# A change to a kernel

A Trainium2 kernel in Tile. Each change is traced through the code before it is run; then its result is given, and at the end why.

## The inputs

From the reference program:

~~~python
D_MODEL = 1024
BATCH = 1
SEQ = 1024
DEPTH = 1
PLE_DIM = 256
N_BRANCH = 4
BRANCH_W = D_MODEL // N_BRANCH
N_IN_BLOCKS = 10
CONV_A_WIDTH = 3
ATT_HEADS = 4
ATT_HEAD_DIM = BRANCH_W // ATT_HEADS
DSW_GROUPS = ((128, 1), (512, 4), (2048, 16))
SGU_CHUNK = 128
SGU_GROUPS = 4
CONF_KERNEL = 31
FFN_HIDDEN = -(-8 * D_MODEL // (3 * 256)) * 256
EPS = 1e-6
kernel_name = 'hybrid_parallel_gated_mixers'
_first_inputs = setup_inputs
_narrow_inputs = setup_inputs
~~~

The reference program's inputs, by name, type and shape:

~~~text
x: float32 [1, 1024, 1024]
p: float32 [1, 1, 1024, 256]
g_mix: float32 [1, 1024]
w_in: float32 [1, 1024, 2560]
conv_a: float32 [1, 3, 256]
sgu_ln_g: float32 [1, 256]
sgu_ln_b: float32 [1, 256]
sgu_w: float32 [1, 4, 128, 128]
sgu_b: float32 [1, 4, 128]
conf_dw: float32 [1, 31, 256]
conf_ln_g: float32 [1, 256]
conf_ln_b: float32 [1, 256]
w_branch: float32 [1, 4, 256, 1024]
w_merge_gate: float32 [1, 4, 1024, 1024]
w_out: float32 [1, 1024, 1024]
g_ffn: float32 [1, 1024]
w_ffn_in: float32 [1, 1024, 5632]
w_ffn_out: float32 [1, 2816, 1024]
g_ple: float32 [1, 1024]
w_ple_gate: float32 [1, 1024, 1024]
w_ple_proj: float32 [1, 256, 1024]
g_final: float32 [1024]
~~~

## The kernel

This version passes the check below.

~~~python
import math
from contextlib import ExitStack
import concourse.bass as bass
import concourse.tile as tile
from concourse import mybir
from concourse._compat import with_exitstack
F32 = mybir.dt.float32
F32R = mybir.dt.float32r
AF = mybir.ActivationFunctionType
ALU = mybir.AluOpType
P = 128
S = 1024
D = 1024
KD = D // P
NB = S // P
HID = 2816
NJ = HID // P
CA = 3
CK = 31
EPS = 1e-6
NEG = 3.0e38
CHUNKS = (2, 4, 4, 4, 4, 4)
V_GMIX, V_GFFN, V_GPLE, V_GFIN = 0, 8, 16, 24
V_CA = 32
V_CK = V_CA + 2 * CA
V_LNG = V_CK + 2 * CK
V_LNB = V_LNG + 2
V_END = V_LNB + 2
@with_exitstack
def mixers_kernel(ctx, tc, xT, pT, vec, mask, sgu_ln, sgu_wT, sgu_b, w_in, w_gate, w_br, w_out,
                  w_fi, w_fo, w_pg, w_pp, outT):
    nc = tc.nc
    const = ctx.enter_context(tc.tile_pool(name="const", bufs=1))
    xp = ctx.enter_context(tc.tile_pool(name="xp", bufs=16))
    wp = ctx.enter_context(tc.tile_pool(name="wp", bufs=2))
    gp = ctx.enter_context(tc.tile_pool(name="gp", bufs=1))
    sm = ctx.enter_context(tc.tile_pool(name="sm", bufs=4))
    psg = ctx.enter_context(tc.tile_pool(name="psg", bufs=3, space=bass.MemoryType.PSUM))
    psa = ctx.enter_context(tc.tile_pool(name="psa", bufs=2, space=bass.MemoryType.PSUM))
    SLOTS = {"T": 5, "sg": 2, "M": 8, "Y0": 4, "Y1": 8, "Y2": 4, "rs": 1}
    def T(name, dt=F32, w=S, tag="T"):
        return gp.tile([P, w], dt, tag=tag, name=name, padded_shape=[P, S], bufs=SLOTS[tag])
    def G(name):
        return psg.tile([P, S], F32, tag="g", name=name)
    def A(name):
        return psa.tile([P, 512], F32, tag="a", name=name)
    vs = const.tile([P, V_END], F32, name="vs")
    nc.sync.dma_start(vs, vec)
    epst = const.tile([P, 1], F32, name="epst")
    nc.vector.memset(epst, EPS)
    onesf = const.tile([P, P], F32, name="onesf")
    nc.vector.memset(onesf, 1.0)
    onesr = const.tile([P, P], F32R, name="onesr")
    nc.vector.tensor_copy(onesr, onesf)
    ident = const.tile([P, P], F32, name="ident")
    nc.gpsimd.affine_select(ident, onesf, pattern=[[-1, P]], compare_op=ALU.is_equal, fill=0.0,
                            base=0, channel_multiplier=1)
    def load_w(name, ap, n=S):
        out = []
        piece = min(n, 512)
        for c in range(0, n, piece):
            raw = wp.tile([P, piece], F32, tag=f"wr{piece}", name=f"{name}r{c}", bufs=2 if piece == 256 else 3)
            nc.sync.dma_start(raw, ap[:, c:c + piece] if len(ap.shape) == 2 else ap)
            hi = wp.tile([P, piece], F32R, tag=f"wh{piece}", name=f"{name}h{c}", bufs=2 if piece == 256 else 3)
            lo = wp.tile([P, piece], F32R, tag=f"wl{piece}", name=f"{name}l{c}", bufs=2 if piece == 256 else 3)
            nc.scalar.copy(hi, raw)
            nc.vector.tensor_sub(lo, raw, hi.bitcast(F32))
            out += [(hi[:, j:j + P], lo[:, j:j + P]) for j in range(0, piece, P)]
        return out
    def mm_k(ps, w, act, first, last, cols=(0, 512)):
        wh, wl = w
        ah, al = act
        n = 512
        for c in cols:
            nc.tensor.matmul(ps[:, c:c + n], wh, ah[:, c:c + n], start=first, stop=False)
        for c in cols:
            nc.tensor.matmul(ps[:, c:c + n], wh, al[:, c:c + n], start=False, stop=False)
        for c in cols:
            nc.tensor.matmul(ps[:, c:c + n], wl, ah[:, c:c + n], start=False, stop=last)
    def gemm(ps, w, acts):
        n = len(acts)
        for k in range(n):
            mm_k(ps, w[k], acts[k], k == 0, k == n - 1)
    class Norm:
        def __init__(self, name, gcol, alloc):
            self.name, self.gcol, self.parts, self.acc, self.alloc = name, gcol, [], None, alloc
        def add(self, k, x):
            g = vs[:, self.gcol + k:self.gcol + k + 1]
            hi, lo = self.alloc(f"{self.name}h{k}", k), self.alloc(f"{self.name}l{k}", k)
            nc.scalar.activation(hi, x, AF.Copy, scale=g)
            nc.vector.scalar_tensor_tensor(lo, x, g, hi.bitcast(F32), ALU.mult, ALU.subtract)
            self.parts.append((hi, lo))
            if self.acc is None:
                self.acc = T(f"{self.name}acc")
                nc.scalar.activation(self.acc, x, AF.Square)
            else:
                sq = T(f"{self.name}sq{k}")
                nc.scalar.activation(sq, x, AF.Square)
                nc.vector.tensor_add(self.acc, self.acc, sq)
        def rstd(self):
            return rsqrt_sum(self.name, self.acc, 1.0 / D, tag="rs")
    def rsqrt_sum(name, acc, scale, w=S, tag="T"):
        hi = T(name + "sh", F32R, w)
        lo = T(name + "sl", F32R, w)
        nc.scalar.copy(hi, acc)
        nc.vector.tensor_sub(lo, acc, hi.bitcast(F32))
        r = T(name + "r", F32, w, tag)
        for c in range(0, w, 512):
            n = min(512, w - c)
            ps = A(name + f"ps{c}")
            nc.tensor.matmul(ps[:, :n], onesr, hi[:, c:c + n], start=True, stop=False)
            nc.tensor.matmul(ps[:, :n], onesr, lo[:, c:c + n], start=False, stop=True)
            nc.scalar.activation(r[:, c:c + n], ps[:, :n], AF.Sqrt, bias=epst, scale=scale)
        nc.vector.reciprocal(r, r)
        return r
    def X(name, k=0):
        return xp.tile([P, S], F32R, tag="x", name=name)
    def Y(name, k):
        return T(name, F32R, S, "Y0" if k < 2 else "Y1" if k < 6 else "Y2")
    n1 = Norm("n1", V_GMIX, X)
    for k in range(KD):
        xt = T(f"x{k}", tag="M")
        nc.sync.dma_start(xt, xT[k * P:(k + 1) * P, :])
        n1.add(k, xt)
    acts = n1.parts
    maskt = T("maskt", tag="M")
    nc.sync.dma_start(maskt, mask)
    def proj_tile(i):
        w = load_w(f"wi{i}", w_in[i])
        ps = G(f"pj{i}")
        gemm(ps, w, acts)
        return ps
    rs = n1.rstd()
    qT, kT, vT = [], [], []
    for ct in range(2):
        for i, lst, nm in ((6 + ct, qT, "q"), (8 + ct, kT, "k")):
            ps = proj_tile(i)
            t = T(f"{nm}{ct}", tag="M")
            if nm == "q":
                nc.vector.scalar_tensor_tensor(t, ps, -(64.0 ** -0.5), rs, ALU.mult, ALU.mult)
            else:
                nc.vector.tensor_mul(t, ps, rs)
            lst.append(t)
    vtok = [T(f"vt{i}", tag="M") for i in range(2)]
    for ct in range(2):
        ps = proj_tile(10 + ct)
        t = T(f"v{ct}")
        nc.vector.tensor_mul(t, ps, rs)
        for half in range(2):
            pa = A(f"vtp{ct}{half}")
            for j in range(4):
                b = half * 4 + j
                nc.tensor.transpose(pa[:, j * P:(j + 1) * P], t[:, b * P:(b + 1) * P], ident)
            nc.scalar.copy(vtok[half].rearrange("p (b c) -> p b c", c=256)[:, :, ct * P:(ct + 1) * P],
                           pa.rearrange("p (b c) -> p b c", c=P))
    yb = [[T(f"yb{ct}{hl}", F32R, S, "Y0") for hl in "hl"] for ct in range(2)]
    prs = [T(f"pr{i}", tag="Y2") for i in range(2)]
    pts = [T(f"pt{i}", tag="Y2") for i in range(2)]
    for b in range(NB):
        L = (b + 1) * P
        osb = sm.tile([P, 256], F32, tag="osb", name=f"osb{b}", bufs=2)
        for h in range(4):
            ct, r0 = h // 2, (h % 2) * 64
            q = qT[ct][r0:r0 + 64, b * P:(b + 1) * P]
            sc = G(f"sc{b}{h}")
            for c in range(0, L, 512):
                n = min(512, L - c)
                nc.tensor.matmul(sc[:, c:c + n], q, kT[ct][r0:r0 + 64, c:c + n], start=True, stop=True)
            pr, pt = prs[h % 2], pts[h % 2]
            nm = sm.tile([P, 1], F32, tag="nm", name=f"nm{b}{h}")
            ls = sm.tile([P, 1], F32, tag="ls", name=f"ls{b}{h}")
            nc.vector.tensor_tensor_reduce(out=pr[:, :L], in0=sc[:, :L], in1=maskt[:, S - L:], scale=1.0,
                                           scalar=NEG, op0=ALU.add, op1=ALU.min, accum_out=nm)
            nc.scalar.activation(pr[:, :L], pr[:, :L], AF.Exp, bias=nm, scale=-1.0, accum_out=ls)
            rl = sm.tile([P, 1], F32, tag="rl", name=f"rl{b}{h}")
            nc.vector.reciprocal(rl, ls)
            for c in range(0, L, 512):
                n = min(512, L - c)
                pa = A(f"ptp{b}{h}{c}")
                for j in range(n // P):
                    nc.tensor.transpose(pa[:, j * P:(j + 1) * P], pr[:, c + j * P:c + (j + 1) * P], ident)
                nc.scalar.copy(pt[:, c:c + n], pa[:, :n])
            po = A(f"po{b}{h}")
            for j in range(b + 1):
                nc.tensor.matmul(po[:, :64], pt[:, j * P:(j + 1) * P],
                                 vtok[j // 4][:, (j % 4) * 256 + h * 64:(j % 4) * 256 + (h + 1) * 64],
                                 start=(j == 0), stop=(j == b))
            nc.vector.tensor_scalar(osb[:, h * 64:(h + 1) * 64], po[:, :64], rl, None, ALU.mult)
        pa = A(f"oT{b}")
        for ct in range(2):
            nc.tensor.transpose(pa[:, ct * P:(ct + 1) * P], osb[:, ct * P:(ct + 1) * P], ident)
        for ct in range(2):
            hi, lo = yb[ct]
            nc.scalar.copy(hi[:, b * P:(b + 1) * P], pa[:, ct * P:(ct + 1) * P])
            nc.vector.tensor_sub(lo[:, b * P:(b + 1) * P], pa[:, ct * P:(ct + 1) * P],
                                 hi[:, b * P:(b + 1) * P].bitcast(F32))
    def parts(name, t, tag):
        if tag == "X":
            hi, lo = X(name + "h"), X(name + "l")
        else:
            hi, lo = T(name + "h", F32R, S, tag), T(name + "l", F32R, S, tag)
        nc.scalar.copy(hi, t)
        nc.vector.tensor_sub(lo, t, hi.bitcast(F32))
        return hi, lo
    def causal_conv(acc, y, col, taps):
        for j in reversed(range(taps)):
            wj = vs[:, col + j:col + j + 1]
            d = taps - 1 - j
            if d == 0:
                nc.vector.tensor_scalar(acc, y, wj, None, ALU.mult)
            else:
                nc.vector.scalar_tensor_tensor(acc[:, d:], y[:, :S - d], wj, acc[:, d:], ALU.mult, ALU.add)
    cv = []
    for ct in range(2):
        ps = proj_tile(18 + ct)
        sg = T(f"cg{ct}")
        nc.vector.tensor_mul(sg, ps, rs)
        nc.scalar.activation(sg, sg, AF.Sigmoid)
        ps = proj_tile(16 + ct)
        y = T(f"cy{ct}", tag="Y1")
        nc.vector.tensor_mul(y, ps, rs)
        nc.vector.tensor_mul(y, y, sg)
        acc = T(f"cacc{ct}", tag="Y1")
        causal_conv(acc, y, V_CK + ct * CK, CK)
        cv.append(acc)
    ya = []
    for ct in range(2):
        ps = proj_tile(2 + ct)
        ac = T(f"ac{ct}", tag="sg")
        nc.vector.tensor_mul(ac, ps, rs)
        ps = proj_tile(4 + ct)
        ax = T(f"ax{ct}", tag="sg")
        nc.vector.tensor_mul(ax, ps, rs)
        nc.vector.tensor_mul(ax, ax, ac)
        causal_conv(ac, ax, V_CA + ct * CA, CA)
        ps = proj_tile(ct)
        nc.vector.tensor_mul(ax, ps, rs)
        nc.vector.tensor_mul(ax, ax, ac)
        ya.append(parts(f"ya{ct}", ax, "Y1"))
    lnb = sm.tile([P, 2, 256], F32, tag="lnb", name="lnb", bufs=1)
    nc.sync.dma_start(lnb, sgu_ln.partition_broadcast(P))
    sgc = T("sgc", F32, 6 * P, "M").rearrange("p (g c) -> p g c", c=P)
    bsg, wst = sgc[:, 0:2, :], sgc[:, 2:6, :]
    for g in range(4):
        nc.sync.dma_start(bsg[(g % 2) * 64:(g % 2) * 64 + 64, g // 2, :], sgu_b[g].partition_broadcast(64))
    nc.sync.dma_start(wst, sgu_wT)
    nc.gpsimd.affine_select(wst, wst, pattern=[[0, 4], [1, P]], compare_op=ALU.is_ge, fill=0.0, base=0,
                            channel_multiplier=-1)
    svt = [T(f"svt{i}", tag="Y1") for i in range(2)]
    for ct in range(2):
        ps = proj_tile(14 + ct)
        t = T(f"sv{ct}")
        nc.vector.tensor_mul(t, ps, rs)
        for half in range(2):
            pa = A(f"svp{ct}{half}")
            for j in range(4):
                b = half * 4 + j
                nc.tensor.transpose(pa[:, j * P:(j + 1) * P], t[:, b * P:(b + 1) * P], ident)
            nc.scalar.copy(svt[half].rearrange("p (b c) -> p b c", c=256)[:, :, ct * P:(ct + 1) * P],
                           pa.rearrange("p (b c) -> p b c", c=P))
    st = sm.tile([P, NB, 6], F32, tag="st", name="st", bufs=1)
    mv = sm.tile([P, NB, 2], F32, tag="mv", name="mv", bufs=1)
    for b in range(NB):
        v = svt[b // 4][:, (b % 4) * 256:(b % 4 + 1) * 256]
        nc.vector.bn_stats(st[:, b, :], v)
        nc.vector.bn_aggr(mv[:, b, :], st[:, b, :])
    sr = sm.tile([P, NB], F32, tag="sr", name="sr", bufs=1)
    nc.scalar.activation(sr, mv[:, :, 1], AF.Sqrt, bias=epst, scale=1.0)
    nc.vector.reciprocal(sr, sr)
    for b in range(NB):
        v = svt[b // 4][:, (b % 4) * 256:(b % 4 + 1) * 256]
        nc.vector.tensor_scalar(v, v, mv[:, b, 0:1], sr[:, b:b + 1], ALU.subtract, ALU.mult)
    for t in svt:
        tv = t.rearrange("p (b c) -> p b c", c=256)
        nc.vector.tensor_mul(tv, tv, lnb[:, 0:1, :].to_broadcast([P, 4, 256]))
        nc.vector.tensor_add(tv, tv, lnb[:, 1:2, :].to_broadcast([P, 4, 256]))
    yc = []
    for ct in range(2):
        ps = proj_tile(12 + ct)
        u = T(f"su{ct}")
        nc.vector.tensor_mul(u, ps, rs)
        mx = G(f"mx{ct}")
        for b in range(NB):
            for g2 in range(2):
                g = 2 * ct + g2
                nc.tensor.matmul(mx[g2 * 64:g2 * 64 + 64, b * P:(b + 1) * P],
                                 svt[b // 4][:, (b % 4) * 256 + g * 64:(b % 4) * 256 + (g + 1) * 64],
                                 wst[:, g, :], start=True, stop=True)
        t = T(f"sy{ct}")
        nc.vector.tensor_add(t.rearrange("p (b c) -> p b c", c=P), mx.rearrange("p (b c) -> p b c", c=P),
                             bsg[:, ct:ct + 1, :].to_broadcast([P, NB, P]))
        nc.vector.tensor_mul(t, t, u)
        yc.append(parts(f"yc{ct}", t, "Y1"))
    mu = G("cmu")
    for c in (0, 512):
        for ct in range(2):
            nc.tensor.matmul(mu[:, c:c + 512], onesf, cv[ct][:, c:c + 512], start=(ct == 0), stop=(ct == 1))
    for ct in range(2):
        nc.vector.scalar_tensor_tensor(cv[ct], mu, -1.0 / 256, cv[ct], ALU.mult, ALU.add)
    sq0, sq1 = T("csq0"), T("csq1")
    nc.scalar.activation(sq0, cv[0], AF.Square)
    nc.scalar.activation(sq1, cv[1], AF.Square)
    nc.vector.tensor_add(sq0, sq0, sq1)
    cr = rsqrt_sum("cln", sq0, 1.0 / 256)
    yd = []
    for ct in range(2):
        nc.vector.tensor_mul(cv[ct], cv[ct], cr)
        t = T(f"cs{ct}")
        nc.scalar.activation(t, cv[ct], AF.Silu, bias=vs[:, V_LNB + ct:V_LNB + ct + 1],
                             scale=vs[:, V_LNG + ct:V_LNG + ct + 1])
        yd.append(parts(f"yd{ct}", t, "Y2"))
    ys = (ya, yb, yc, yd)
    mgs = []
    for m in range(KD):
        mg = T(f"mg{m}", tag="M")
        for n, br in enumerate((0, 2, 1, 3)):
            w = load_w(f"wg{m}{br}", w_gate[br, m])
            ps = G(f"gt{m}{br}")
            gemm(ps, w, acts)
            sg = T(f"sg{m}{br}", tag="sg")
            nc.vector.tensor_mul(sg, ps, rs)
            nc.scalar.activation(sg, sg, AF.Sigmoid)
            pb = G(f"br{m}{br}")
            gemm(pb, load_w(f"wb{m}{br}", w_br[m, :, br * 256:(br + 1) * 256], 256), ys[br])
            if n == 0:
                nc.vector.tensor_mul(mg, sg, pb)
            else:
                nc.vector.tensor_mul(sg, sg, pb)
                nc.vector.tensor_add(mg, mg, sg)
        mgs.append(mg)
    mgs = [parts(f"m{m}", mg, "X") for m, mg in enumerate(mgs)]
    n2 = Norm("n2", V_GFFN, Y)
    x1 = []
    def finish_x(ps, m, norm, res, new=False):
        t = T(f"{norm.name}x{m}", tag="M") if new else res
        nc.vector.tensor_add(t, ps, res)
        norm.add(m, t)
        return t
    for m in range(KD):
        xr = T(f"xr{m}", tag="sg")
        nc.sync.dma_start(xr, xT[m * P:(m + 1) * P, :])
        ps = G(f"wo{m}")
        gemm(ps, load_w(f"wo{m}", w_out[m]), mgs)
        x1.append(finish_x(ps, m, n2, xr, True))
    r2 = n2.rstd()
    n3 = Norm("n3", V_GPLE, Y)
    x2 = []
    j = 0
    for ci, cn in enumerate(CHUNKS):
        fs = []
        k0 = j
        for _ in range(cn):
            pg = G(f"fg{j}")
            gemm(pg, load_w(f"wfg{j}", w_fi[j]), n2.parts)
            t = T(f"ft{j}", tag="sg")
            nc.vector.tensor_mul(t, pg, r2)
            nc.scalar.activation(t, t, AF.Silu)
            pu = G(f"fu{j}")
            gemm(pu, load_w(f"wfu{j}", w_fi[NJ + j]), n2.parts)
            nc.vector.tensor_mul(t, t, pu)
            nc.vector.tensor_mul(t, t, r2)
            fs.append(parts(f"f{j}", t, "X"))
            j += 1
        last = ci == len(CHUNKS) - 1
        per = 4 // cn
        for m0 in range(0, KD, per):
            w = load_w(f"wfo{ci}_{m0}", w_fo[:, m0:m0 + per, k0:k0 + cn, :], 512)
            for mm in range(per):
                m = m0 + mm
                ps = G(f"fo{ci}_{m}")
                gemm(ps, w[mm * cn:(mm + 1) * cn], fs)
                if last:
                    x2.append(finish_x(ps, m, n3, x1[m]))
                else:
                    nc.vector.tensor_add(x1[m], x1[m], ps)
    r3 = n3.rstd()
    def xparts(name, ap):
        t = T(name + "r", tag="sg")
        nc.sync.dma_start(t, ap)
        return parts(name, t, "X")
    pp = [xparts(f"pp{k}", pT[k * P:(k + 1) * P, :]) for k in range(2)]
    wpp = []
    for i in range(2):
        hi, lo = xparts(f"wpp{i}", w_pp[:, i * S:(i + 1) * S])
        wpp += [(hi[:, c:c + P], lo[:, c:c + P]) for c in range(0, S, P)]
    H = S // 2
    for hf in range(2):
        c0 = hf * H
        acc = T(f"oacc{hf}", F32, H)
        for m in range(KD):
            w = load_w(f"wpg{hf}{m}", w_pg[m])
            pg = A(f"pg{hf}{m}")
            po = A(f"pq{hf}{m}")
            for ps, ww, aa in ((pg, w, n3.parts), (po, wpp[2 * m:2 * m + 2], pp)):
                n = len(aa)
                for k in range(n):
                    mm_k(ps, ww[k], [t[:, c0:c0 + H] for t in aa[k]], k == 0, k == n - 1, cols=(0,))
            t = T(f"pt{hf}{m}", F32, H)
            nc.vector.tensor_mul(t, pg, r3[:, c0:c0 + H])
            nc.scalar.activation(t, t, AF.Sigmoid)
            nc.vector.tensor_mul(t, t, po)
            xs = x2[m][:, c0:c0 + H]
            nc.vector.tensor_add(xs, xs, t)
            if m == 0:
                nc.scalar.activation(acc, xs, AF.Square)
            else:
                nc.scalar.activation(t, xs, AF.Square)
                nc.vector.tensor_add(acc, acc, t)
        rf = rsqrt_sum(f"fin{hf}", acc, 1.0 / D, H)
        for m in range(KD):
            xs = x2[m][:, c0:c0 + H]
            nc.vector.scalar_tensor_tensor(xs, xs, vs[:, V_GFIN + m:V_GFIN + m + 1], rf, ALU.mult, ALU.mult)
            (nc.sync if m % 2 else nc.scalar).dma_start(outT[m * P:(m + 1) * P, c0:c0 + H], xs)
def _mask():
    import numpy as np
    i = np.arange(P)[:, None]
    col = np.arange(S)[None, :]
    d = i + P * (NB - 1 - col // P) - col % P
    n = ((d >= 0) & (d <= 128)).astype(np.int64)
    n += (d >= 0) & (d <= 512) & (d % 4 == 0)
    n += (d >= 0) & (d <= 2048) & (d % 16 == 0)
    out = np.full((P, S), NEG, np.float32)
    for c in (1, 2, 3):
        out[n == c] = -math.log(c)
    return out
def _layout(i):
    import numpy as np
    def tiles(w):
        k, m = w.shape
        return np.ascontiguousarray(w.reshape(k // P, P, m // P, P).transpose(2, 1, 0, 3)).reshape(m // P, P, k)
    def cols(v):
        return v.reshape(-1, P).T
    def taps(w):
        return np.concatenate([w[:, c * P:(c + 1) * P].T for c in range(2)], 1)
    a = {k: np.asarray(v) for k, v in i.items()}
    out = {}
    out["xT"] = a["x"][0].T
    out["pT"] = a["p"][0, 0].T
    out["vec"] = np.concatenate([cols(a["g_mix"][0]), cols(a["g_ffn"][0]), cols(a["g_ple"][0]), cols(a["g_final"]),
                                 taps(a["conv_a"][0]), taps(a["conf_dw"][0]),
                                 cols(a["conf_ln_g"][0]), cols(a["conf_ln_b"][0])], 1)
    out["mask"] = _mask()
    out["sgu_ln"] = np.stack([a["sgu_ln_g"][0], a["sgu_ln_b"][0]])
    out["sgu_wT"] = a["sgu_w"][0].transpose(2, 0, 1)
    out["sgu_b"] = a["sgu_b"][0]
    out["w_in"] = tiles(a["w_in"][0])
    out["w_gate"] = np.stack([tiles(w) for w in a["w_merge_gate"][0]])
    wb = a["w_branch"][0].reshape(4, 2, P, KD, P)
    out["w_br"] = wb.transpose(3, 2, 0, 1, 4).reshape(KD, P, S)
    out["w_out"] = tiles(a["w_out"][0])
    out["w_fi"] = tiles(a["w_ffn_in"][0])
    out["w_fo"] = a["w_ffn_out"][0].reshape(NJ, P, KD, P).transpose(1, 2, 0, 3)
    out["w_pg"] = tiles(a["w_ple_gate"][0])
    out["w_pp"] = a["w_ple_proj"][0].reshape(2, P, KD, P).transpose(1, 2, 0, 3).reshape(P, 2 * S)
    return {k: np.ascontiguousarray(v) for k, v in out.items()}
def kernel(**inputs):
    import numpy as np
    import concourse.bacc as bacc
    from concourse.bass_utils import run_bass_kernel_spmd as run
    nc = bacc.Bacc("TRN2", target_bir_lowering=False, num_devices=1, dynamic_dma_scratch_size=1024)
    arrays, args = {}, []
    for name, a in _layout(inputs).items():
        arrays[f"in_{name}"] = a
        args.append(nc.dram_tensor(f"in_{name}", a.shape, mybir.dt.from_np(a.dtype), kind="ExternalInput").ap())
    args.append(nc.dram_tensor("out_0", (D, S), F32, kind="ExternalOutput").ap())
    with tile.TileContext(nc) as tc:
        mixers_kernel(tc, *args)
    r = run(nc, [arrays], core_ids=[0])
    return np.ascontiguousarray(r.results[0]["out_0"].T)[None]
~~~

## The check

Each version is built for the chip and then run in the instruction-level simulator with its race detector on. The run must end, and the outputs must be finite and agree with the reference within bounds. A version can fail by a data race, a semaphore race, a deadlock, NaN or inf, wrong values, a read of memory that it has not written, or a refusal by the build. The simulator fills memory that was never written with NaN and refuses most reads of bytes that still belong to an earlier tile. Tile gives a tile its slot at its first write; tiles of one tag take their slots in the order in which the code first writes them, while other ready work may be reordered; a deadlock over slots is found when the kernel is built.

## Change 1, to the kernel above

~~~diff
--- before.py
+++ after.py
@@ -27,7 +27,7 @@
 V_LNB = V_LNG + 2
 V_END = V_LNB + 2
 @with_exitstack
-def mixers_kernel(ctx, tc, xT, pT, vec, mask, sgu_ln, sgu_wT, sgu_b, w_in, w_gate, w_br, w_out,
+def mixers_kernel(ctx, tc, xT, pT, vec, mask, sgu_ln, sgu_wT, sgu_b, w_in, w_tok, w_gate, w_br, w_out,
                   w_fi, w_fo, w_pg, w_pp, outT):
     nc = tc.nc
     const = ctx.enter_context(tc.tile_pool(name="const", bufs=1))
@@ -35,13 +35,19 @@
     wp = ctx.enter_context(tc.tile_pool(name="wp", bufs=2))
     gp = ctx.enter_context(tc.tile_pool(name="gp", bufs=1))
     sm = ctx.enter_context(tc.tile_pool(name="sm", bufs=4))
-    psg = ctx.enter_context(tc.tile_pool(name="psg", bufs=3, space=bass.MemoryType.PSUM))
+    psg = ctx.enter_context(tc.tile_pool(name="psg", bufs=2, space=bass.MemoryType.PSUM))
     psa = ctx.enter_context(tc.tile_pool(name="psa", bufs=2, space=bass.MemoryType.PSUM))
-    SLOTS = {"T": 5, "sg": 2, "M": 8, "Y0": 4, "Y1": 8, "Y2": 4, "rs": 1}
+    SLOTS = {"T": 4, "sg": 2, "at": 5, "vt": 2, "mk": 1, "sc": 1, "Y0": 4, "YA": 4, "YC": 4, "Y2": 4, "rs": 1}
+    BIG = ("at",) * 5 + ("vt",) * 2 + ("sc",)
     def T(name, dt=F32, w=S, tag="T"):
         return gp.tile([P, w], dt, tag=tag, name=name, padded_shape=[P, S], bufs=SLOTS[tag])
+    def M(name, k):
+        return T(name, tag=BIG[k])
+    turn = {"n": 0, "cycle": ("g", "g", "s")}
     def G(name):
-        return psg.tile([P, S], F32, tag="g", name=name)
+        tag = turn["cycle"][turn["n"] % len(turn["cycle"])]
+        turn["n"] += 1
+        return psg.tile([P, S], F32, tag=tag, name=name, bufs=2 if tag == "g" else 1)
     def A(name):
         return psa.tile([P, 512], F32, tag="a", name=name)
     vs = const.tile([P, V_END], F32, name="vs")
@@ -83,117 +89,189 @@
             mm_k(ps, w[k], acts[k], k == 0, k == n - 1)
     class Norm:
         def __init__(self, name, gcol, alloc):
-            self.name, self.gcol, self.parts, self.acc, self.alloc = name, gcol, [], None, alloc
+            self.name, self.gcol, self.parts, self.sums, self.alloc = name, gcol, [], [], alloc
         def add(self, k, x):
             g = vs[:, self.gcol + k:self.gcol + k + 1]
             hi, lo = self.alloc(f"{self.name}h{k}", k), self.alloc(f"{self.name}l{k}", k)
             nc.scalar.activation(hi, x, AF.Copy, scale=g)
             nc.vector.scalar_tensor_tensor(lo, x, g, hi.bitcast(F32), ALU.mult, ALU.subtract)
             self.parts.append((hi, lo))
-            if self.acc is None:
-                self.acc = T(f"{self.name}acc")
-                nc.scalar.activation(self.acc, x, AF.Square)
+            sq = T(f"{self.name}sq{k}")
+            nc.scalar.activation(sq, x, AF.Square)
+            if k == 0:
+                self.sums = [sq]
+            elif k < KD - 1:
+                nc.vector.tensor_add(self.sums[0], self.sums[0], sq)
             else:
-                sq = T(f"{self.name}sq{k}")
-                nc.scalar.activation(sq, x, AF.Square)
-                nc.vector.tensor_add(self.acc, self.acc, sq)
+                self.sums.append(sq)
         def rstd(self):
-            return rsqrt_sum(self.name, self.acc, 1.0 / D, tag="rs")
-    def rsqrt_sum(name, acc, scale, w=S, tag="T"):
-        hi = T(name + "sh", F32R, w)
-        lo = T(name + "sl", F32R, w)
-        nc.scalar.copy(hi, acc)
-        nc.vector.tensor_sub(lo, acc, hi.bitcast(F32))
+            return rsqrt_sum(self.name, self.sums, 1.0 / D, tag="rs")[0]
+    def rsqrt_sum(name, sums, scale, w=S, tag="T"):
+        nb = w // P
+        ps = A(name + "ss")
+        for b in range(nb):
+            for i, t in enumerate(sums):
+                nc.tensor.matmul(ps[:, b:b + 1], t[:, b * P:(b + 1) * P], onesf[:, 0:1], start=(i == 0),
+                                 stop=(i == len(sums) - 1))
+        sr = sm.tile([P, nb], F32, tag="sr", name=name + "sr", bufs=2, padded_shape=[P, NB])
+        nc.scalar.activation(sr, ps[:, :nb], AF.Sqrt, bias=epst, scale=scale)
+        nc.vector.reciprocal(sr, sr)
+        dg = T(name + "dg", F32, w)
+        nc.vector.tensor_mul(dg.rearrange("p (b c) -> p b c", c=P), ident.unsqueeze(1).to_broadcast([P, nb, P]),
+                             sr.unsqueeze(2).to_broadcast([P, nb, P]))
         r = T(name + "r", F32, w, tag)
         for c in range(0, w, 512):
             n = min(512, w - c)
             ps = A(name + f"ps{c}")
-            nc.tensor.matmul(ps[:, :n], onesr, hi[:, c:c + n], start=True, stop=False)
-            nc.tensor.matmul(ps[:, :n], onesr, lo[:, c:c + n], start=False, stop=True)
-            nc.scalar.activation(r[:, c:c + n], ps[:, :n], AF.Sqrt, bias=epst, scale=scale)
-        nc.vector.reciprocal(r, r)
-        return r
+            for j in range(0, n, P):
+                nc.tensor.matmul(ps[:, j:j + P], onesf, dg[:, c + j:c + j + P], start=True, stop=True)
+            nc.scalar.copy(r[:, c:c + n], ps[:, :n])
+        return r, sr
     def X(name, k=0):
         return xp.tile([P, S], F32R, tag="x", name=name)
     def Y(name, k):
-        return T(name, F32R, S, "Y0" if k < 2 else "Y1" if k < 6 else "Y2")
+        return T(name, F32R, S, ("Y0", "YA", "YC", "Y2")[k // 2])
+    first = (18, 16, 6)
+    ps1 = {i: G(f"pj{i}") for i in first}
+    w1 = {}
+    for n, i in enumerate(first):
+        w1[i] = [T(f"w1{hl}{i}", F32R, S, "Y0" if n < 2 else "YA") for hl in "hl"]
     n1 = Norm("n1", V_GMIX, X)
     for k in range(KD):
-        xt = T(f"x{k}", tag="M")
+        xt = M(f"x{k}", k)
         nc.sync.dma_start(xt, xT[k * P:(k + 1) * P, :])
+        if k % 4 == 0:
+            for i in first:
+                raw = wp.tile([P, 512], F32, tag="wr512", name=f"w1r{i}{k}", bufs=3)
+                nc.sync.dma_start(raw, w_in[i, :, k * P:k * P + 512])
+                hi, lo = (t[:, k * P:k * P + 512] for t in w1[i])
+                nc.scalar.copy(hi, raw)
+                nc.vector.tensor_sub(lo, raw, hi.bitcast(F32))
         n1.add(k, xt)
+        for i in first:
+            mm_k(ps1[i], [t[:, k * P:(k + 1) * P] for t in w1[i]], n1.parts[k], k == 0, k == KD - 1)
     acts = n1.parts
-    maskt = T("maskt", tag="M")
+    turn["cycle"] = ("g",)
+    maskt = T("maskt", tag="mk")
     nc.sync.dma_start(maskt, mask)
     def proj_tile(i):
+        if i in ps1:
+            return ps1[i]
         w = load_w(f"wi{i}", w_in[i])
         ps = G(f"pj{i}")
         gemm(ps, w, acts)
         return ps
-    rs = n1.rstd()
-    qT, kT, vT = [], [], []
-    for ct in range(2):
-        for i, lst, nm in ((6 + ct, qT, "q"), (8 + ct, kT, "k")):
+    rs, rtok = rsqrt_sum("n1", n1.sums, 1.0 / D, tag="rs")
+    rt = sm.tile([P, NB], F32, tag="rt", name="rt", bufs=1)
+    nc.vector.tensor_copy(rt, rtok)
+    def proj_tok(name, w_t, outs):
+        for half in range(2):
+            ps = [G(f"{name}{half}{j}") for j in range(2)]
+            for c in range(4):
+                raw = wp.tile([P, 512], F32, tag="wr512", name=f"{name}r{half}{c}", bufs=3)
+                nc.sync.dma_start(raw, w_t[:, c * 512:(c + 1) * 512])
+                hi = wp.tile([P, 512], F32R, tag="wh512", name=f"{name}h{half}{c}", bufs=3)
+                lo = wp.tile([P, 512], F32R, tag="wl512", name=f"{name}l{half}{c}", bufs=3)
+                nc.scalar.copy(hi, raw)
+                nc.vector.tensor_sub(lo, raw, hi.bitcast(F32))
+                for kk in range(2):
+                    k = 2 * c + kk
+                    wh, wl = hi[:, kk * 256:(kk + 1) * 256], lo[:, kk * 256:(kk + 1) * 256]
+                    for j in range(4):
+                        o = ps[j // 2][:, (j % 2) * 512:(j % 2) * 512 + 256]
+                        b = half * 4 + j
+                        ah, al = (t[:, b * P:(b + 1) * P] for t in acts[k])
+                        nc.tensor.matmul(o, ah, wh, start=(k == 0), stop=False)
+                        nc.tensor.matmul(o, ah, wl, start=False, stop=False)
+                        nc.tensor.matmul(o, al, wh, start=False, stop=(k == KD - 1))
+            for j in range(4):
+                b = half * 4 + j
+                nc.vector.tensor_scalar(outs[b], ps[j // 2][:, (j % 2) * 512:(j % 2) * 512 + 256], rt[:, b:b + 1],
+                                        None, ALU.mult)
+    cv, cy = [], []
+    def conf_gate(ct):
+        ps = proj_tile(18 + ct)
+        sg = T(f"cg{ct}")
+        nc.vector.tensor_mul(sg, ps, rs)
+        nc.scalar.activation(sg, sg, AF.Sigmoid)
+        ps = proj_tile(16 + ct)
+        y = T(f"cy{ct}", tag="YC")
+        nc.vector.tensor_mul(y, ps, rs)
+        nc.vector.tensor_mul(y, y, sg)
+        cy.append(y)
+    vtok = [T(f"vt{i}", tag="vt") for i in range(2)]
+    def qk(ct):
+        qs, kd = [], []
+        kl = None
+        for nm, i in (("q", 6 + ct), ("k", 8 + ct)):
             ps = proj_tile(i)
-            t = T(f"{nm}{ct}", tag="M")
+            t = T(f"{nm}{ct}")
             if nm == "q":
                 nc.vector.scalar_tensor_tensor(t, ps, -(64.0 ** -0.5), rs, ALU.mult, ALU.mult)
+                for h in range(2):
+                    a, b = slice(h * 64, h * 64 + 64), slice(64 - h * 64, 128 - h * 64)
+                    d = T(f"qs{ct}{h}", F32R, S, "at")
+                    nc.scalar.copy(d[a, :], t[a, :])
+                    nc.vector.tensor_sub(d[b, :], t[a, :], d[a, :].bitcast(F32))
+                    qs.append(d)
             else:
                 nc.vector.tensor_mul(t, ps, rs)
-            lst.append(t)
-    vtok = [T(f"vt{i}", tag="M") for i in range(2)]
-    for ct in range(2):
-        ps = proj_tile(10 + ct)
-        t = T(f"v{ct}")
-        nc.vector.tensor_mul(t, ps, rs)
-        for half in range(2):
-            pa = A(f"vtp{ct}{half}")
-            for j in range(4):
-                b = half * 4 + j
-                nc.tensor.transpose(pa[:, j * P:(j + 1) * P], t[:, b * P:(b + 1) * P], ident)
-            nc.scalar.copy(vtok[half].rearrange("p (b c) -> p b c", c=256)[:, :, ct * P:(ct + 1) * P],
-                           pa.rearrange("p (b c) -> p b c", c=P))
+                kl = T(f"kl{ct}", F32R, S, "at")
+                for h in range(2):
+                    a, b = slice(h * 64, h * 64 + 64), slice(64 - h * 64, 128 - h * 64)
+                    d = T(f"kd{ct}{h}", F32R, S, "at")
+                    nc.scalar.copy(d[a, :], t[a, :])
+                    nc.scalar.copy(d[b, :], t[a, :])
+                    nc.vector.tensor_sub(kl[a, :], t[a, :], d[a, :].bitcast(F32))
+                    kd.append(d)
+        return qs, kd, kl
     yb = [[T(f"yb{ct}{hl}", F32R, S, "Y0") for hl in "hl"] for ct in range(2)]
     prs = [T(f"pr{i}", tag="Y2") for i in range(2)]
     pts = [T(f"pt{i}", tag="Y2") for i in range(2)]
-    for b in range(NB):
-        L = (b + 1) * P
-        osb = sm.tile([P, 256], F32, tag="osb", name=f"osb{b}", bufs=2)
-        for h in range(4):
-            ct, r0 = h // 2, (h % 2) * 64
-            q = qT[ct][r0:r0 + 64, b * P:(b + 1) * P]
-            sc = G(f"sc{b}{h}")
-            for c in range(0, L, 512):
-                n = min(512, L - c)
-                nc.tensor.matmul(sc[:, c:c + n], q, kT[ct][r0:r0 + 64, c:c + n], start=True, stop=True)
-            pr, pt = prs[h % 2], pts[h % 2]
-            nm = sm.tile([P, 1], F32, tag="nm", name=f"nm{b}{h}")
-            ls = sm.tile([P, 1], F32, tag="ls", name=f"ls{b}{h}")
-            nc.vector.tensor_tensor_reduce(out=pr[:, :L], in0=sc[:, :L], in1=maskt[:, S - L:], scale=1.0,
-                                           scalar=NEG, op0=ALU.add, op1=ALU.min, accum_out=nm)
-            nc.scalar.activation(pr[:, :L], pr[:, :L], AF.Exp, bias=nm, scale=-1.0, accum_out=ls)
-            rl = sm.tile([P, 1], F32, tag="rl", name=f"rl{b}{h}")
-            nc.vector.reciprocal(rl, ls)
-            for c in range(0, L, 512):
-                n = min(512, L - c)
-                pa = A(f"ptp{b}{h}{c}")
-                for j in range(n // P):
-                    nc.tensor.transpose(pa[:, j * P:(j + 1) * P], pr[:, c + j * P:c + (j + 1) * P], ident)
-                nc.scalar.copy(pt[:, c:c + n], pa[:, :n])
-            po = A(f"po{b}{h}")
-            for j in range(b + 1):
-                nc.tensor.matmul(po[:, :64], pt[:, j * P:(j + 1) * P],
-                                 vtok[j // 4][:, (j % 4) * 256 + h * 64:(j % 4) * 256 + (h + 1) * 64],
-                                 start=(j == 0), stop=(j == b))
-            nc.vector.tensor_scalar(osb[:, h * 64:(h + 1) * 64], po[:, :64], rl, None, ALU.mult)
-        pa = A(f"oT{b}")
-        for ct in range(2):
-            nc.tensor.transpose(pa[:, ct * P:(ct + 1) * P], osb[:, ct * P:(ct + 1) * P], ident)
-        for ct in range(2):
-            hi, lo = yb[ct]
-            nc.scalar.copy(hi[:, b * P:(b + 1) * P], pa[:, ct * P:(ct + 1) * P])
-            nc.vector.tensor_sub(lo[:, b * P:(b + 1) * P], pa[:, ct * P:(ct + 1) * P],
-                                 hi[:, b * P:(b + 1) * P].bitcast(F32))
+    def attend(ct, qs, kd, kl):
+        for b in range(NB):
+            L = (b + 1) * P
+            osb = sm.tile([P, P], F32, tag="osb", name=f"osb{ct}{b}", bufs=2)
+            for h in range(2):
+                a = slice(h * 64, h * 64 + 64)
+                sc = psg.tile([P, S], F32, tag="s", name=f"sc{ct}{b}{h}", bufs=1)
+                q = qs[h][:, b * P:(b + 1) * P]
+                for c in range(0, L, 512):
+                    n = min(512, L - c)
+                    nc.tensor.matmul(sc[:, c:c + n], q, kd[h][:, c:c + n], start=True, stop=False)
+                    nc.tensor.matmul(sc[:, c:c + n], q[a, :], kl[a, c:c + n], start=False, stop=True)
+                pr, pt = prs[h], pts[h]
+                nm = sm.tile([P, 1], F32, tag="nm", name=f"nm{ct}{b}{h}")
+                ls = sm.tile([P, 1], F32, tag="ls", name=f"ls{ct}{b}{h}")
+                nc.vector.tensor_tensor_reduce(out=pr[:, :L], in0=sc[:, :L], in1=maskt[:, S - L:], scale=1.0,
+                                               scalar=NEG, op0=ALU.add, op1=ALU.min, accum_out=nm)
+                nc.scalar.activation(pr[:, :L], pr[:, :L], AF.Exp, bias=nm, scale=-1.0, accum_out=ls)
+                rl = sm.tile([P, 1], F32, tag="rl", name=f"rl{ct}{b}{h}")
+                nc.vector.reciprocal(rl, ls)
+                for c in range(0, L, 512):
+                    n = min(512, L - c)
+                    pa = A(f"ptp{ct}{b}{h}{c}")
+                    for j in range(n // P):
+                        nc.tensor.transpose(pa[:, j * P:(j + 1) * P], pr[:, c + j * P:c + (j + 1) * P], ident)
+                    nc.scalar.copy(pt[:, c:c + n], pa[:, :n])
+                po = A(f"po{ct}{b}{h}")
+                hc = ct * P + h * 64
+                for j in range(b + 1):
+                    nc.tensor.matmul(po[:, :64], pt[:, j * P:(j + 1) * P],
+                                     vtok[j // 4][:, (j % 4) * 256 + hc:(j % 4) * 256 + hc + 64],
+                                     start=(j == 0), stop=(j == b))
+                nc.vector.tensor_scalar(osb[:, h * 64:(h + 1) * 64], po[:, :64], rl, None, ALU.mult)
+            pa = A(f"oT{ct}{b}")
+            nc.tensor.transpose(pa[:, :P], osb, ident)
+            hi, lo = (t[:, b * P:(b + 1) * P] for t in yb[ct])
+            nc.scalar.copy(hi, pa[:, :P])
+            nc.vector.tensor_sub(lo, pa[:, :P], hi.bitcast(F32))
+    conf_gate(0)
+    at0 = qk(0)
+    proj_tok("vp", w_tok[0], [vtok[b // 4][:, (b % 4) * 256:(b % 4 + 1) * 256] for b in range(NB)])
+    conf_gate(1)
+    attend(0, *at0)
+    attend(1, *qk(1))
     def parts(name, t, tag):
         if tag == "X":
             hi, lo = X(name + "h"), X(name + "l")
@@ -210,61 +288,38 @@
                 nc.vector.tensor_scalar(acc, y, wj, None, ALU.mult)
             else:
                 nc.vector.scalar_tensor_tensor(acc[:, d:], y[:, :S - d], wj, acc[:, d:], ALU.mult, ALU.add)
-    cv = []
-    for ct in range(2):
-        ps = proj_tile(18 + ct)
-        sg = T(f"cg{ct}")
-        nc.vector.tensor_mul(sg, ps, rs)
-        nc.scalar.activation(sg, sg, AF.Sigmoid)
-        ps = proj_tile(16 + ct)
-        y = T(f"cy{ct}", tag="Y1")
-        nc.vector.tensor_mul(y, ps, rs)
-        nc.vector.tensor_mul(y, y, sg)
-        acc = T(f"cacc{ct}", tag="Y1")
-        causal_conv(acc, y, V_CK + ct * CK, CK)
-        cv.append(acc)
     ya = []
     for ct in range(2):
         ps = proj_tile(2 + ct)
-        ac = T(f"ac{ct}", tag="sg")
+        ac = T(f"ac{ct}")
         nc.vector.tensor_mul(ac, ps, rs)
         ps = proj_tile(4 + ct)
-        ax = T(f"ax{ct}", tag="sg")
+        ax = T(f"ax{ct}")
         nc.vector.tensor_mul(ax, ps, rs)
         nc.vector.tensor_mul(ax, ax, ac)
         causal_conv(ac, ax, V_CA + ct * CA, CA)
         ps = proj_tile(ct)
         nc.vector.tensor_mul(ax, ps, rs)
         nc.vector.tensor_mul(ax, ax, ac)
-        ya.append(parts(f"ya{ct}", ax, "Y1"))
+        ya.append(parts(f"ya{ct}", ax, "YA"))
     lnb = sm.tile([P, 2, 256], F32, tag="lnb", name="lnb", bufs=1)
     nc.sync.dma_start(lnb, sgu_ln.partition_broadcast(P))
-    sgc = T("sgc", F32, 6 * P, "M").rearrange("p (g c) -> p g c", c=P)
+    sgc = T("sgc", F32, 6 * P, "sc").rearrange("p (g c) -> p g c", c=P)
     bsg, wst = sgc[:, 0:2, :], sgc[:, 2:6, :]
     for g in range(4):
         nc.sync.dma_start(bsg[(g % 2) * 64:(g % 2) * 64 + 64, g // 2, :], sgu_b[g].partition_broadcast(64))
     nc.sync.dma_start(wst, sgu_wT)
     nc.gpsimd.affine_select(wst, wst, pattern=[[0, 4], [1, P]], compare_op=ALU.is_ge, fill=0.0, base=0,
                             channel_multiplier=-1)
-    svt = [T(f"svt{i}", tag="Y1") for i in range(2)]
-    for ct in range(2):
-        ps = proj_tile(14 + ct)
-        t = T(f"sv{ct}")
-        nc.vector.tensor_mul(t, ps, rs)
-        for half in range(2):
-            pa = A(f"svp{ct}{half}")
-            for j in range(4):
-                b = half * 4 + j
-                nc.tensor.transpose(pa[:, j * P:(j + 1) * P], t[:, b * P:(b + 1) * P], ident)
-            nc.scalar.copy(svt[half].rearrange("p (b c) -> p b c", c=256)[:, :, ct * P:(ct + 1) * P],
-                           pa.rearrange("p (b c) -> p b c", c=P))
+    svt = [T(f"svt{i}", tag="sg") for i in range(2)]
+    proj_tok("sp", w_tok[1], [svt[b // 4][:, (b % 4) * 256:(b % 4 + 1) * 256] for b in range(NB)])
     st = sm.tile([P, NB, 6], F32, tag="st", name="st", bufs=1)
     mv = sm.tile([P, NB, 2], F32, tag="mv", name="mv", bufs=1)
     for b in range(NB):
         v = svt[b // 4][:, (b % 4) * 256:(b % 4 + 1) * 256]
         nc.vector.bn_stats(st[:, b, :], v)
         nc.vector.bn_aggr(mv[:, b, :], st[:, b, :])
-    sr = sm.tile([P, NB], F32, tag="sr", name="sr", bufs=1)
+    sr = sm.tile([P, NB], F32, tag="svr", name="svr", bufs=1)
     nc.scalar.activation(sr, mv[:, :, 1], AF.Sqrt, bias=epst, scale=1.0)
     nc.vector.reciprocal(sr, sr)
     for b in range(NB):
@@ -279,40 +334,46 @@
         ps = proj_tile(12 + ct)
         u = T(f"su{ct}")
         nc.vector.tensor_mul(u, ps, rs)
-        mx = G(f"mx{ct}")
-        for b in range(NB):
-            for g2 in range(2):
-                g = 2 * ct + g2
-                nc.tensor.matmul(mx[g2 * 64:g2 * 64 + 64, b * P:(b + 1) * P],
-                                 svt[b // 4][:, (b % 4) * 256 + g * 64:(b % 4) * 256 + (g + 1) * 64],
-                                 wst[:, g, :], start=True, stop=True)
         t = T(f"sy{ct}")
-        nc.vector.tensor_add(t.rearrange("p (b c) -> p b c", c=P), mx.rearrange("p (b c) -> p b c", c=P),
-                             bsg[:, ct:ct + 1, :].to_broadcast([P, NB, P]))
+        for half in range(2):
+            mx = A(f"mx{ct}{half}")
+            for j in range(4):
+                for g2 in range(2):
+                    g = 2 * ct + g2
+                    nc.tensor.matmul(mx[g2 * 64:g2 * 64 + 64, j * P:(j + 1) * P],
+                                     svt[half][:, j * 256 + g * 64:j * 256 + (g + 1) * 64],
+                                     wst[:, g, :], start=True, stop=True)
+            nc.vector.tensor_add(t[:, half * 512:(half + 1) * 512].rearrange("p (b c) -> p b c", c=P),
+                                 mx.rearrange("p (b c) -> p b c", c=P),
+                                 bsg[:, ct:ct + 1, :].to_broadcast([P, 4, P]))
         nc.vector.tensor_mul(t, t, u)
-        yc.append(parts(f"yc{ct}", t, "Y1"))
-    mu = G("cmu")
+        yc.append(parts(f"yc{ct}", t, "YC"))
+    for ct in range(2):
+        acc = T(f"cacc{ct}", tag="YC")
+        causal_conv(acc, cy[ct], V_CK + ct * CK, CK)
+        cv.append(acc)
     for c in (0, 512):
+        mu = A(f"cmu{c}")
         for ct in range(2):
-            nc.tensor.matmul(mu[:, c:c + 512], onesf, cv[ct][:, c:c + 512], start=(ct == 0), stop=(ct == 1))
-    for ct in range(2):
-        nc.vector.scalar_tensor_tensor(cv[ct], mu, -1.0 / 256, cv[ct], ALU.mult, ALU.add)
+            nc.tensor.matmul(mu, onesf, cv[ct][:, c:c + 512], start=(ct == 0), stop=(ct == 1))
+        for ct in range(2):
+            y = cv[ct][:, c:c + 512]
+            nc.vector.scalar_tensor_tensor(y, mu, -1.0 / 256, y, ALU.mult, ALU.add)
     sq0, sq1 = T("csq0"), T("csq1")
     nc.scalar.activation(sq0, cv[0], AF.Square)
     nc.scalar.activation(sq1, cv[1], AF.Square)
-    nc.vector.tensor_add(sq0, sq0, sq1)
-    cr = rsqrt_sum("cln", sq0, 1.0 / 256)
+    cr = rsqrt_sum("cln", [sq0, sq1], 1.0 / 256)[0]
     yd = []
     for ct in range(2):
         nc.vector.tensor_mul(cv[ct], cv[ct], cr)
-        t = T(f"cs{ct}")
-        nc.scalar.activation(t, cv[ct], AF.Silu, bias=vs[:, V_LNB + ct:V_LNB + ct + 1],
+        nc.scalar.activation(cv[ct], cv[ct], AF.Silu, bias=vs[:, V_LNB + ct:V_LNB + ct + 1],
                              scale=vs[:, V_LNG + ct:V_LNG + ct + 1])
-        yd.append(parts(f"yd{ct}", t, "Y2"))
+        yd.append(parts(f"yd{ct}", cv[ct], "Y2"))
     ys = (ya, yb, yc, yd)
+    turn["cycle"] = ("g", "g", "s")
     mgs = []
     for m in range(KD):
-        mg = T(f"mg{m}", tag="M")
+        mg = M(f"mg{m}", m)
         for n, br in enumerate((0, 2, 1, 3)):
             w = load_w(f"wg{m}{br}", w_gate[br, m])
             ps = G(f"gt{m}{br}")
@@ -332,7 +393,7 @@
     n2 = Norm("n2", V_GFFN, Y)
     x1 = []
     def finish_x(ps, m, norm, res, new=False):
-        t = T(f"{norm.name}x{m}", tag="M") if new else res
+        t = M(f"{norm.name}x{m}", m) if new else res
         nc.vector.tensor_add(t, ps, res)
         norm.add(m, t)
         return t
@@ -386,27 +447,27 @@
     H = S // 2
     for hf in range(2):
         c0 = hf * H
-        acc = T(f"oacc{hf}", F32, H)
+        sums = []
         for m in range(KD):
             w = load_w(f"wpg{hf}{m}", w_pg[m])
-            pg = A(f"pg{hf}{m}")
-            po = A(f"pq{hf}{m}")
-            for ps, ww, aa in ((pg, w, n3.parts), (po, wpp[2 * m:2 * m + 2], pp)):
+            pg = G(f"pg{hf}{m}")
+            for c, ww, aa in ((512, wpp[2 * m:2 * m + 2], pp), (0, w, n3.parts)):
                 n = len(aa)
                 for k in range(n):
-                    mm_k(ps, ww[k], [t[:, c0:c0 + H] for t in aa[k]], k == 0, k == n - 1, cols=(0,))
+                    mm_k(pg[:, c:c + H], ww[k], [t[:, c0:c0 + H] for t in aa[k]], k == 0, k == n - 1, cols=(0,))
             t = T(f"pt{hf}{m}", F32, H)
-            nc.vector.tensor_mul(t, pg, r3[:, c0:c0 + H])
+            nc.vector.tensor_mul(t, pg[:, :H], r3[:, c0:c0 + H])
             nc.scalar.activation(t, t, AF.Sigmoid)
-            nc.vector.tensor_mul(t, t, po)
+            nc.vector.tensor_mul(t, t, pg[:, 512:512 + H])
             xs = x2[m][:, c0:c0 + H]
             nc.vector.tensor_add(xs, xs, t)
-            if m == 0:
-                nc.scalar.activation(acc, xs, AF.Square)
+            sq = T(f"osq{hf}{m}", F32, H, "sg") if m in (0, KD - 1) else t
+            nc.scalar.activation(sq, xs, AF.Square)
+            if m in (0, KD - 1):
+                sums.append(sq)
             else:
-                nc.scalar.activation(t, xs, AF.Square)
-                nc.vector.tensor_add(acc, acc, t)
-        rf = rsqrt_sum(f"fin{hf}", acc, 1.0 / D, H)
+                nc.vector.tensor_add(sums[0], sums[0], sq)
+        rf = rsqrt_sum(f"fin{hf}", sums, 1.0 / D, H)[0]
         for m in range(KD):
             xs = x2[m][:, c0:c0 + H]
             nc.vector.scalar_tensor_tensor(xs, xs, vs[:, V_GFIN + m:V_GFIN + m + 1], rf, ALU.mult, ALU.mult)
@@ -444,6 +505,9 @@
     out["sgu_wT"] = a["sgu_w"][0].transpose(2, 0, 1)
     out["sgu_b"] = a["sgu_b"][0]
     out["w_in"] = tiles(a["w_in"][0])
+    out["w_tok"] = np.stack([np.ascontiguousarray(
+        a["w_in"][0][:, c:c + 256].reshape(KD, P, 256).transpose(1, 0, 2)).reshape(P, KD * 256)
+        for c in (10 * P, 14 * P)])
     out["w_gate"] = np.stack([tiles(w) for w in a["w_merge_gate"][0]])
     wb = a["w_branch"][0].reshape(4, 2, P, KD, P)
     out["w_br"] = wb.transpose(3, 2, 0, 1, 4).reshape(KD, P, S)
~~~

### Trace

1. The hunks, in order.
 - Signature: new `w_tok`.
 - Pools: "g" 2 slots, new PSUM tag "s" 1 slot. `SLOTS` drops "M" and "Y1", adds "at" 5, "vt" 2, "mk" 1, "sc" 1, "YA" 4, "YC" 4; "T" goes 5 to 4. `M(name, k)` maps k to a tag through `BIG`; `G` cycles over tags.
 - `Norm`/`rsqrt_sum`: a list of sums, token sums by matmul, a diagonal tile `dg` (tag "T"), small `sr`.
 - Head: `w1` tiles in "Y0"/"YA", three projections interleaved with the loading of x.
 - `proj_tok` (token-major v and sgu v), `conf_gate`, `qk` (hi/lo split of q and k), `attend` per channel tile.
 - Conf branch: the gated `cy` is kept in "YC"; the convolution moves below the sgu branch. `svt` goes to "sg", `mx` and `cmu` to `A`.
 - Merge, `finish_x`: `M`. Tail: `pg` and projection share one G tile; sums in "sg".
 - Host: `w_tok` layout.

2. PSUM space. "g" is 2 x 2 banks, "s" 1 x 2, "a" 2 x 1: 4 + 2 + 2 = 8 banks, which is all of PSUM and no more.

3. SBUF space. The gp slots are 4+2+5+2+1+1+4+4+4+4+1 = 32, against 5+2+8+4+8+4+1 = 32 before, each 4 KiB. In sm, `osb` shrinks from 1024 to 512 bytes twice; `sr`, `svr` and `rt` add about a hundred bytes. The total does not grow.

4. `rsqrt_sum`. For `b` = 0, `ps[:, 0:1]` takes a start matmul with `sums[0]`, then one with `sums[1]` and stop. `b` = 1 starts in the same bank: does its start spoil column 0? The Trainium skill (PSUM) says that `first_mm` clears bits, not data, and group 0 is already closed, so column 0 keeps its sum. The last trip, `b` = 7, is the same. Column b of `sr` then holds the rstd of tokens b*128+p. `dg` is ident times that, and `onesf` against it yields r[i, j] = sr of token j. `ident` and `onesf` are written at the start. Both operands are F32, and the moving size 1 lies inside the limit.

5. Head. `ps1` tiles 18, 16 and 6 take "g", "g", "s". `w1` fills Y0 with four tiles and YA with two. At k = 0 columns 0:512 are loaded, at k = 4 columns 512:1024; trip k reads columns k*128 to (k+1)*128, so k = 3 reads up to 512 and k = 7 up to 1024, always written earlier. The x tiles occupy at x5, vt x2, sc x1; all are read within `n1.add`. In "T", `sq0` and `sq7` remain and the rest pass through, so four slots are enough.

6. `qk`. For h = 0, a = 0:64 and b = 64:128; `d[a]` gets hi, `d[b]` gets t[a] minus hi. For h = 1 the halves swap. Are two inputs in different quadrants? `t[a, :]` and `d[a, :]` start in the same one. `kd` holds hi in both halves, so the 128-row product is hi·hi + lo·hi, and `q[a, :]` with `kl[a, ...]` adds hi·lo. `kl` has both halves written before `attend`. The "at" tiles are 2 + 1 + 2 = 5; those of `qk(1)` come after the last reader in `attend(0)`. The full-array matmul and the 64-row one into the same bank go in order, since matmuls complete in program order according to the Trainium skill (TensorE). This closes.

7. `proj_tok`. Four token blocks per half take four banks in two "g" tiles; `o` is 256 wide in its own bank, so the open groups never share a bank. `w_tok` column k*256+m matches `kk` and `c`: c = 3, kk = 1 gives k = 7, columns 1792:2048. Host order `w_in`, `w_tok`, `w_gate` matches the signature. `pj18` and `pj16` are evacuated in `conf_gate(0)` before "g" is asked for again, and `pj6` in `qk(0)` before `sc` takes "s".

8. Tag "YA": `w1` of 6 is dead after the head, then `ya0` and `ya1` take 4 slots. Tag "Y2": prs and pts, 4, dead after `attend(1)`; then yd, 4. Tag "sg": svt, 2, dead after the `mx` matmuls. Those fit.

9. Tag "YC", 4 slots. First writes in code order: `conf_gate(0)` writes `cy0` (slot 1); `conf_gate(1)` writes `cy1` (slot 2). Neither is consumed there; `cy.append(y)` keeps both for `causal_conv(acc, cy[ct], ...)`. Then the sgu loop: `yc.append(parts(f"yc{ct}", t, "YC"))` at ct = 0 writes `yc0h` and `yc0l` (slots 3 and 4). At ct = 1, `yc1h` is the fifth live tile. Which of the four can be released first?

10. `yc0h` and `yc0l` are in `ys` and are read by `gemm(pb, ..., ys[br])` in the merge loop through m = 7, and br = 2 at m = 0 comes after `yd` has been built from `cv`. `cy0` and `cy1` are read only by `causal_conv(acc, cy[ct], V_CK + ct * CK, CK)`, and `acc = T(f"cacc{ct}", tag="YC")` stands after the yc loop and itself takes a "YC" slot. Could the scheduler run the convolution ahead of `yc1h`? Tiles of one tag are first written in code order, so `cacc0` comes after `yc1l`. So `yc1h` waits for `cy0` to be released, `cy0` for the conv into `cacc0`, and `cacc0` for its turn behind `yc1h`: a cycle. Even with that order relaxed at this point, `cacc0` would need a fifth slot. The old code had eight "Y1" slots and ran the convolution first, so `cy` had died before.

11. Remaining places. In the tail, `pg[:, c:c + H]` with c = 512 and 0 uses one bank each; `sums` holds two "sg" tiles per half, released at `rsqrt_sum`; `t` uses one "T". The `M` tags in the merge have k = 7 in "sc", where `sgc` is dead after the yc loop. For n2/n3, Y0, YA, YC and Y2 take two pairs each, which fits four slots; no second fault appears.

12. Weighing: the arithmetic and PSUM changes hold up. The cycle over the four "YC" slots is fixed by code order, present on every schedule and found at the build, before any value is computed. The forecast is a slot deadlock at `yc1h`.

Verdict before the run: it deadlocks (chance of passing: 3 in 100).

### Result

The version deadlocked.

~~~text
DeadlockException: Deadlock detected!
Tile yc1h_2701 (needed by I-2703, InstTensorCopy from kernel.py::280) is waiting for a slot of tag 'YC' of pool 'gp' (bufs=4); all of that tag's slots are held by cy0_385, cy1_845, yc0h_2612, yc0l_2613.
Tile wb10h0_3238 (needed by I-3240, InstTensorCopy from kernel.py::72) is waiting for a slot of tag 'wh256' of pool 'wp' (bufs=2); all of that tag's slots are held by wb02h0_2982, wb03h0_3152.
Tile wb11r0_3405 (needed by I-3406, InstDMACopy from kernel.py::69) is waiting for a slot of tag 'wr256' of pool 'wp' (bufs=2); all of that tag's slots are held by wb10r0_3236, wb12r0_3320.
Tile sg03_3146 (needed by I-3147, InstTensorTensor from kernel.py::382) is waiting for a slot of tag 'sg' of pool 'gp' (bufs=2); all of that tag's slots are held by sg01_3061, sg02_2976.
Tile wg11h512_3348 (needed by I-3350, InstTensorCopy from kernel.py::72) is waiting for a slot of tag 'wh512' of pool 'wp' (bufs=3); all of that tag's slots are held by wg11h0_3342, wg12h0_3257, wg12h512_3263.
Tile wg20r0_3511 (needed by I-3512, InstDMACopy from kernel.py::69) is waiting for a slot of tag 'wr512' of pool 'wp' (bufs=3); all of that tag's slots are held by wg11r512_3346, wg13r0_3425, wg13r512_3431.
If the tiles on a line above must be live at the same time, raise bufs= for their tag or give some of them another tag.
  line 530, in kernel: with tile.TileContext(nc) as tc:
~~~

## Trying a fix

Steps 9 and 10 found this: `yc1h` waits for tag 'YC' of pool 'gp' (bufs=4), held by `cy0`, `cy1`, `yc0h` and `yc0l`. A repair must build the `yc` parts after `yd`; holding `sy0` and `sy1` in "T" needs no extra slot.

~~~diff
--- before.py
+++ after.py
@@ -348,5 +348,5 @@
                                  bsg[:, ct:ct + 1, :].to_broadcast([P, 4, P]))
         nc.vector.tensor_mul(t, t, u)
-        yc.append(parts(f"yc{ct}", t, "YC"))
+        yc.append(t)
     for ct in range(2):
         acc = T(f"cacc{ct}", tag="YC")
@@ -370,4 +370,5 @@
                              scale=vs[:, V_LNG + ct:V_LNG + ct + 1])
         yd.append(parts(f"yd{ct}", cv[ct], "Y2"))
+    yc = [parts(f"yc{ct}", t, "YC") for ct, t in enumerate(yc)]
     ys = (ya, yb, yc, yd)
     turn["cycle"] = ("g", "g", "s")
~~~

"YC" now takes `cy0`, `cy1`, `cacc0`, `cacc1`, then four parts as those are released; both accumulators die once `yd` exists. The new load is on "T": `sy0`, `sy1`, `csq0` and `csq1` fill its four slots, and the diagonal and `clnr` follow when the token sums have read the squares. That closes without a cycle. What remains is a fault after the build, such as in the split attention products, which the deadlock kept from running. Chance of passing: 83 in 100.

The patched version passed the check.

The pass confirms that the build now orders all instructions and that the outputs agree; the patched version was not run on a chip. The patch cures the fault. It gives up splitting `yc` early, and `sy0` and `sy1` hold two "T" slots meanwhile. "A repair must build the `yc` parts after `yd`" is too strong: by the slot counts, writing `cacc0` and `cacc1` first, before the yc loop, would also break the cycle.

## Why change 1 failed

The deciding rule is that first writes of one tag keep code order, which the check states; the slot count is in the code. A tile whose last reader writes into the same tag therefore needs that reader's output to come before the tiles that wait for its slot. Before the change, `"Y1"` had 8 slots and each convolution directly followed its gate, so the gated inputs were released early.

On a chip. The build stops while the instructions are being ordered, so no program exists and nothing reaches a chip.

The trace in hindsight. Steps 9 and 10 decided it, and the run bore them out. The slot totals of steps 2 and 3 recount to 8 banks and to 32 before and 32 after. The patched version keeps the token-major projections, the split scores, the diagonal `rsqrt_sum` and the shared tail tile, so its pass in the simulator agrees with steps 2 to 8 and 11. No second fault showed.

To carry over. When a change delays a tile's last reader, list the first writes of its tag in code order and check whether that reader's own output needs a slot of the same tag behind the tile that waits. Here four slots, two held inputs and two long-lived outputs closed the cycle.
